# A change to a kernel

A Trainium2 kernel in raw Bass. Each change is traced through the code before it is run; then its result is given, and at the end why.

## The inputs

From the reference program:

~~~python
D_MODEL = 1024
BATCH = 1
SEQ = 512
DEPTH = 2
HEAD_DIM = 64
A_Q_HEADS = 8
A_KV_HEADS = 2
WINDOW = 128
ROPE_DIM = HEAD_DIM // 4
ROPE_THETA = 500000.0
B_HEADS = 4
B_DK = 64
B_DV = 64
C_HEADS = 4
C_DK = 64
C_DV = 64
CONV_WIDTH = 4
CHUNK = 64
D_FF = -(-8 * D_MODEL // (3 * 256)) * 256
D_MIX = A_Q_HEADS * HEAD_DIM + B_HEADS * B_DV + C_HEADS * C_DV
C_CONV_CH = C_HEADS * (2 * C_DK + C_DV)
IN_SIZES = (A_Q_HEADS * HEAD_DIM, A_KV_HEADS * HEAD_DIM, A_KV_HEADS * HEAD_DIM,
            B_HEADS * B_DK, B_HEADS * B_DK, B_HEADS * B_DV, B_HEADS * B_DV,
            C_CONV_CH, C_HEADS * C_DV, C_HEADS, C_HEADS)
D_IN = sum(IN_SIZES)
NORM_EPS = 1e-6
GRID_W = 64
CTX_LEN = 256
A_HEADS = 8
A_HEAD_DIM = 64
ROPE_THETA_2 = 10000.0
Q_BLOCK = 128
B_HEAD_DIM = 128
B_CHUNK = 128
B_CONV = 3
POOL_WINDOWS = (2, 4, 8, 16)
POOL_GROUP = D_MODEL // 4
N_EXPERTS = 16
EC_FACTOR = 2
D_EXPERT = 1024
A_Q = A_HEADS * A_HEAD_DIM
A_KV = A_KV_HEADS * A_HEAD_DIM
def setup_inputs(seed=0):
    out = dict(first_inputs(seed))
    for name, value in second_inputs(seed + 1).items():
        if name != "x":
            out[name + "_2"] = value
    return out
def setup_inputs(seed=0):
    import zlib
    import numpy as np
    out = dict(_drawn_inputs(seed))
    spreads = {}
    factors = {'attn_q_norm': 8.0,
     'attn_k_norm': 8.0,
     'attn_sinks': 8.0,
     'hgrn_out_norm': 5.556,
     'gdn_out_norm': 7.043,
     'ctx_2': 3.091,
     'g_norm1_2': 8.0,
     'g_norm2_2': 6.673,
     'g_qnorm_2': 8.0,
     'g_knorm_2': 8.0,
     'g_hnorm_2': 8.0,
     'g_final_2': 2.965}
    for name, (base, spread) in spreads.items():
        noise = np.random.default_rng([zlib.crc32(name.encode()), seed]).standard_normal(out[name].shape)
        drawn = base * np.exp(spread * noise) if base else spread * noise
        out[name] = __import__('jax').numpy.asarray(drawn.astype(out[name].dtype))
    for name, factor in factors.items():
        out[name] = (out[name] * factor).astype(out[name].dtype)
    return out
~~~

## The kernel

This version passes the check below. Parts that the changes do not touch are left out, as marked.

~~~python
from contextlib import ExitStack
import numpy as np
import concourse.bass as bass
from concourse import mybir
ALU = mybir.AluOpType
ACT = mybir.ActivationFunctionType
F32 = mybir.dt.float32
I32 = mybir.dt.int32
F32R = mybir.dt.float32r
AX = mybir.AxisListType
P = 128
D = 1024
KB = D // P
T = 512
NT = T // P
TC = 256
# ... lines 17 to 24 left out
H1 = 4
LEVELS = (64, 32, 16, 8, 4, 2, 1)
# ... lines 27 to 37 left out
PAD = 8
# ... lines 39 to 42 left out
def constants():
    i = np.arange(P)
    row, col = i[:, None], i[None, :]
# ... lines 46 to 93 left out
    for w in POOLS:
        lo, hi = w // 2, w - 1 - w // 2
        n = np.clip(t + hi, 0, T - 1) - np.clip(t - lo, 0, T - 1) + 1
        pool[f"count{w}"] = np.broadcast_to((1.0 / n)[None, :], (P, T))
    return c, first, even, pool
def packed(tables):
    at, n = {}, 0
    for name, a in tables.items():
        at[name] = (n, n + a.shape[1])
        n += a.shape[1]
    return np.ascontiguousarray(np.concatenate([np.asarray(a, np.float32) for a in tables.values()], 1)), at
def columns(v):
# ... lines 106 to 110 left out
def parameters(a):
    t = {}
    for l in range(2):
        t[f"norm_mix{l}"] = columns(a["norm_mix"][l])
        t[f"norm_ffn{l}"] = columns(a["norm_ffn"][l])
        t[f"ada_b{l}"] = columns(a["ada_b"][l])
# ... lines 117 to 120 left out
        t[f"conv{l}"] = np.concatenate([columns(w) for w in a["gdn_conv_w"][l]], 1)
# ... lines 122 to 124 left out
        t[f"lb{l}"] = columns(a["hgrn_lb_logits"][l])
        t[f"b_mod{l}"] = columns(a["b_mod_2"][l])
        t[f"norm1{l}"] = columns(a["g_norm1_2"][l])
        t[f"norm2{l}"] = columns(a["g_norm2_2"][l])
        t[f"router{l}"] = np.asarray(a["w_router_2"][l]).reshape(KB, P, E).transpose(1, 0, 2).reshape(P, KB * E)
    t["c"] = columns(a["c"][0])
    t["c2"] = columns(a["c_2"][0])
    t["c_ctx"] = columns(a["c_ctx_2"])
    t["gq"] = twice(a["g_qnorm_2"][0])
    t["gk"] = twice(a["g_knorm_2"][0])
    t["conv_e"] = np.concatenate([columns(w) for w in a["w_conv_2"][0]], 1)
    t["b_gate"] = rows(a["b_gate_2"][0])
    t["hnorm"] = columns(a["g_hnorm_2"][0])
    t["s_pool"] = columns(a["s_pool_2"][0])
    t["final"] = columns(a["g_final_2"])
# ... lines 140 to 142 left out
        self.weights, self.layer, self.v, self.cond, self.to = weights, layer, v, cond, to
# ... lines 144 to 160 left out
SIGNALS = {
    "x_in": "DMA: x has landed", "const_in": "DMA: constants, parameters, tables, positions",
    "pos_in": "DMA: the positions again", "stored": "DMA: the output is in DRAM",
    "stage": "an engine is through with a stage",
    "act_step": "ScalarE: its last linked instruction is done", "dve_step": "VectorE: its last linked instruction is done",
    "panel_used": "TensorE: a panel of the ring is free",
    "lb": "VectorE: difference of the bounds' logits", "lb_exp": "ScalarE: its exponential",
    "cond_exp": "ScalarE: exp(-c)", "cond": "VectorE: silu(c), repeated",
    "mod_row": "TensorE: a modulation vector as four rows", "mod_sb": "ScalarE: those rows in SBUF",
    "mod_tr": "TensorE: the rows turned to columns", "mod_ready": "VectorE: a modulation vector as columns",
    "half_used": "TensorE: the upper halves of a panel may be replaced", "hi": "ScalarE: the upper halves of a panel or block", "lo": "VectorE: its lower halves",
    "sq": "ScalarE: squares of a block", "sq_sum": "TensorE: the sums of squares so far",
    "rstd": "ScalarE: reciprocal root of the mean square", "xn": "VectorE: a normalised block",
    "h": "ScalarE: a block of the modulated norm", "lin": "TensorE: a block of a projection",
    "proj": "ScalarE: that block in SBUF", "y": "TensorE: a block of the mixer's output", "y_used": "VectorE: added to x",
    "gn_sq": "ScalarE: squares", "gn_sum": "TensorE: their sums over a head", "gn_rstd": "ScalarE: reciprocal root",
    "gn": "VectorE: a block normalised by head", "gated": "VectorE: times its gate", "trig": "VectorE: angles", "trig_sb": "ScalarE: their sines",
    "rot": "TensorE: the rotated halves", "roped": "VectorE: a block with rope",
    "krep_pad": "VectorE: zeros before the first key",
    "krep": "TensorE: a k head in both halves", "krep_sb": "ScalarE: in SBUF",
    "vt": "TensorE: v by tokens", "vt_sb": "ScalarE: in SBUF",
    "score": "TensorE: a head's scores", "smax": "VectorE: masked, and their maxima", "pexp": "ScalarE: exponentials",
    "w_mixed": "VectorE: a head's output by tokens, normalised", "probT": "TensorE: turned", "probT_sb": "ScalarE: in SBUF",
    "att": "TensorE: a head's output", "e_att": "TensorE: the output of a pair of heads", "e_out": "VectorE: in SBUF",
    "e_recip": "VectorE: reciprocal sums", "e_rows": "TensorE: two heads' reciprocal sums along the free dimension",
# ... lines 186 to 191 stand in the diff
    "b_ds": "TensorE: what a chunk adds", "b_out": "TensorE: the output",
    "conv": "VectorE: a convolved block", "conv_exp": "ScalarE: exp(-x)", "conv_done": "ScalarE: its silu",
    "g_gates": "TensorE: the gates by tokens", "g_gates_sb": "ScalarE: in SBUF, exp(-b), exp(a_log)",
    "g_v": "TensorE: v by tokens", "g_v_raw": "ScalarE: in SBUF", "g_sum": "VectorE: a + dt", "g_ln": "ScalarE: log(1 + exp(-|a|))",
    "g_g": "VectorE: log decays", "g_cum": "TensorE: their sums", "g_cols": "ScalarE: in SBUF",
    "g_rows": "TensorE: a head's sums along the free dimension", "g_eg": "ScalarE: their exponentials",
    "g_diffs": "VectorE: their differences", "g_diff": "VectorE: clamped", "g_decay": "ScalarE: decays",
    "g_kdiff": "VectorE: distance to the chunk's end", "g_kdf": "ScalarE: its decay", "g_brows": "TensorE: a head's beta rows",
    "g_kb": "VectorE: k beta", "g_k": "TensorE: k by tokens", "g_k_sb": "ScalarE: in SBUF",
    "g_score": "TensorE: a head's products", "g_acc": "VectorE: with decay", "g_y": "VectorE: the first level's inverse",
    "g_t": "TensorE: it, turned", "g_t_sb": "ScalarE: in SBUF", "g_al": "VectorE: a level's blocks of two heads",
    "g_x": "TensorE: A T", "g_x_sb": "ScalarE: in SBUF", "g_dy": "TensorE: X^T Y", "g_dt": "TensorE: T X",
    "g_yt": "VectorE: Y of a level", "g_tt": "VectorE: T of a level",
    "g_state": "VectorE: the state before a chunk", "w_att": "TensorE: a head's output by tokens", "g_r": "TensorE: k S", "g_rhs": "VectorE: v - k S",
    "g_vn": "TensorE: T (v - k S)", "g_vn_sb": "ScalarE: in SBUF", "g_ds": "TensorE: the output, and what a chunk adds",
    "gu": "TensorE: a block of gate, then of up", "ff_exp": "ScalarE: silu(gate)", "ff": "VectorE: silu(gate) up",
    "down": "TensorE: a block of the output", "down_x": "VectorE: added to x",
    "ctx_in": "DMA: the context and the layer's tables", "pool_in": "DMA: the pooling tables",
    "lin_c": "TensorE: a block of the context's projection", "proj_c": "ScalarE: in SBUF",
    "m_gates": "TensorE: gates by tokens", "m_raw": "ScalarE: in SBUF", "m_tok": "TensorE: a tile of v or k by tokens",
    "m_tok_sb": "ScalarE: in SBUF", "m_sp": "VectorE: gates with bias", "m_ln": "ScalarE: log(1 + exp(-|f|))",
    "m_lf": "VectorE: log forget gates", "m_b": "TensorE: their sums", "m_b_sb": "ScalarE: in SBUF",
    "m_a": "VectorE: input gates less the sums", "m_rows": "TensorE: a step's row of them, on all partitions",
    "m_cols": "VectorE: a step's exponents", "m_ws": "ScalarE: weights of keys and of the state",
    "m_log": "VectorE: log weights", "m_exp": "ScalarE: weights", "m_qk": "TensorE: q k", "m_w": "VectorE: weighted scores",
    "m_wT": "TensorE: turned", "m_wT_sb": "ScalarE: in SBUF", "m_inter": "TensorE: q against the state",
    "m_num": "TensorE: scores against v", "m_kw": "VectorE: weighted keys", "m_ds": "TensorE: what a step adds",
    "m_state": "VectorE: the state after a step", "m_ss": "VectorE: sums of squares", "m_rs": "ScalarE: reciprocal roots",
    "m_h": "VectorE: normalised output", "m_hT": "TensorE: a head of it by features",
    "r_logits": "TensorE: router logits by experts", "r_raw_sb": "ScalarE: in SBUF", "r_turned": "TensorE: logits by tokens",
    "r_sub": "VectorE: less their maxima", "r_exp": "ScalarE: exponentials",
    "r_tok": "TensorE: h by tokens, half a tile", "r_tok_sb": "ScalarE: in SBUF", "r_aff": "VectorE: affinities",
    "r_affT": "TensorE: turned", "r_affT_sb": "ScalarE: in SBUF", "r_thr": "VectorE: each expert's 64th largest",
    "r_thr_rows": "TensorE: on all partitions", "r_thr_sb": "ScalarE: in SBUF", "r_marks": "VectorE: marks to be counted",
    "r_count": "TensorE: their running counts", "r_pg": "VectorE: a tile's gates by slot", "r_pgT": "TensorE: turned",
    "r_pgT_sb": "ScalarE: in SBUF", "x_sel": "TensorE: a pair's tokens", "x_sel_sb": "ScalarE: in SBUF",
    "e_gate": "TensorE: a pair's gates", "e_up": "TensorE: its ups", "e_exp": "ScalarE: silu(gate)",
    "e_act": "VectorE: silu(gate) up", "aT": "TensorE: turned", "aT_sb": "ScalarE: in SBUF",
# ... lines 230 to 235 stand in the diff
    "m_rs": "g_kdf", "r_exp": "g_ln", "r_affT_sb": "g_cols", "r_thr_sb": "g_k_sb", "e_exp": "ff_exp",
    "m_gates": "g_gates", "m_tok": "b_v", "m_b": "b_kdT", "m_wT": "g_t", "r_tok": "g_v",
    "r_affT": "g_cum", "r_thr_rows": "g_k", "half_used": "g_k", "x_sel": "g_vn",
    "r_raw_sb": "vt_sb", "r_turned": "b_score", "m_rows": "b_score", "m_ds": "b_ds", "m_qk": "g_r", "w_att": "g_r", "m_inter": "g_brows", "m_num": "g_score",
    "m_w": "g_rhs", "m_kw": "g_al",
}
def build(nc, args, out, par):
    a = args
    general, first_t, even_t, pool_t = (packed(t)[1] for t in constants())
    with ExitStack() as ctx:
        sizes = {"ring": RING * PANEL, "consts": general["freq"][1], "stage_tables": pool_t["count16"][1],
                 "params": par["final"][1], "x": KB * T, "h": KB * T, "mix": KB * T, "proj": 23 * T, "work": 15 * T,
# ... lines 248 to 252 left out
        halves_of = place(ctx, "_halves", F32R)
        ring, consts, stage_tables, params = (plain[n] for n in ("ring", "consts", "stage_tables", "params"))
        x, h, mix = (plain[n].rearrange("p (k t) -> p k t", k=KB) for n in ("x", "h", "mix"))
        proj_all, work, small = (plain[n] for n in ("proj", "work", "small"))
        proj = proj_all[:, :].rearrange("p (k t) -> p k t", k=23)
        ps = ctx.enter_context(nc.psum_tensor("ps", [P, 8, 512], F32))
# ... lines 259 to 263 left out
        def table(where, name):
            return stage_tables[:, where[name][0]:where[name][1]]
        def param(name, k=None):
            lo, hi = par[name]
            return params[:, lo:hi] if k is None else params[:, lo + k:lo + k + 1]
        def cut(buffer, start, size, **shape):
            v = buffer[:, start:start + size]
            if not shape:
                return v
            names_ = " ".join(shape)
            return v.rearrange(f"p ({names_}) -> p {names_}", **shape)
        cond = cut(small, 0, 8 * 8, v=8, k=8)
        mod = cut(small, 64, 96, w=2, v=6, k=8)
        coef = cut(small, 160, 32, w=4, k=8)
        stats = small[:, 192:640]
        mixflat = mix.rearrange("p k t -> p (k t)")
        creps = [cut(mixflat, at, KB * 32, k=KB, r=32) for at in (3072, 3328)]
        mod_rows = cut(mixflat, 3584, 512, b=2, n=256)
        creps_late, mod_rows_late = cut(proj_all, 10240, KB * 32, k=KB, r=32), cut(proj_all, 10496, 512, b=2, n=256)
        hflat = h.rearrange("p k t -> p (k t)")
        ones, ident, halves = const("ones"), const("ident"), const("halves")
        def two(buffer, at):
            return cut(buffer, at, 2 * T, b=2, t=T)
        def four(buffer, at):
            return cut(buffer, at, 4 * T, h=4, t=T)
        hbuf = h.rearrange("p k t -> p (k t)")
        sq, rstd = two(work, 1024), two(work, 2048)
        cos_t, sin_t = work[:, 0:T], work[:, T:2 * T]
        rope_a, rope_b = two(work, 3072), two(work, 4096)
        gn_sq, gn_rstd = sq, two(work, 6144)
        out_sq, out_rstd = two(work, 4096), two(work, 5120)
        krep = work[:, 5120:5120 + 2 * 640].rearrange("p (g t) -> p g t", g=2)
        prob = hbuf[:, 0:2048].rearrange("p (i n k) -> p i n k", i=2, n=4)
        probT = cut(hbuf, 2048, 1024, j=8, q=P)
        vtok, w_tok = cut(hbuf, 3072, 512, n=4, f=P), cut(work, 0, 2048, n=4, f=T)
        positions = work[:, 7168:7680].bitcast(I32)
        trig_a, trig_k = work[:, 4096:4608], work[:, 4608:5120]
        conv_dst = two(work, 3072)
# ... lines 302 to 309 stand in the diff
        g_X = four(proj_all, 2048)
        g_vt, g_kdt = cut(proj_all, 4096, 1024, c=4, f=256), cut(proj_all, 5120, 1024, c=4, f=256)
        g_kb = two(proj_all, 9216)
        g_qk, g_L = four(hbuf, 0), four(hbuf, 2048)
        g_al = (four(proj_all, 0), g_L)
        g_eg = two(proj_all, 0)
        g_s = cut(work, 7168, 256, b=2, e=P)
        g_rhs, g_vnew, g_stmp = work[:, 7424:7680], work[:, 6144:6400], cut(work, 6400, 256, b=2, e=P)
        g_g, g_beta, g_gt, g_tot, g_kdf, g_last = (stats[:, 64 + 16 * i:80 + 16 * i] for i in range(6))
        g_sp = stats[:, 160:224]
        x_ctx = cut(proj_all, 0, 2048, k=KB, t=TC)
        hc_lo, hc_hi = cut(work, 0, 2048, k=KB, t=TC), cut(work, 2048, 2048, k=KB, t=TC)
        block_hi = [cut(work, at, 1024, k=KB, n=P) for at in (4096, 5120)]
        e_sq, e_rstd, c_sq = two(proj_all, 14 * T), two(proj_all, 16 * T), cut(proj_all, 10 * T, 2048, k=KB, t=TC)
        c_rstd = cut(proj_all, 18 * T, T, b=2, t=TC)
        e_dst, c_dst = two(proj_all, 16 * T), cut(proj_all, 2 * T, T, b=2, t=TC)
        e_in_sq, e_in_rstd = e_dst, two(proj_all, 14 * T)
        def ctx_proj(i):
            if 2 <= i < 8:
                return work[:, 6144 + (i - 2) * TC:6144 + (i - 1) * TC]
            if i in (1, 10):
                return {1: proj_all[:, 22 * T:22 * T + TC], 10: proj_all[:, 5 * T:5 * T + TC]}[i]
            at = even_t["mask_b"][1] + {0: 0, 8: 1, 9: 2}[i] * TC
            return stage_tables[:, at:at + TC]
        e_krep, e_vtok = cut(hbuf, 0, 1536, g=2, t=768), cut(hbuf, 1536, 768, j=6, f=P)
        e_prob, e_probT = cut(work, 0, 1536, i=2, k=768), cut(work, 1536, 1536, i=2, j=6, q=P)
        e_den = stats[:, 64:96]
        m_kt, m_vt = cut(hbuf, 0, 3072, j=6, f=T), cut(work, 0, 3072, j=6, f=T)
        m_wT, m_z = cut(hbuf, 3072, 1024, i=8, t=P), cut(work, 3072, 1024, i=8, e=P)
        m_h = cut(work, 4096, 2048, j=4, f=T)
        m_wt_raw, m_kw, m_tmp = (cut(proj_all, 1024 * i, 1024, i=8, t=P) for i in range(3))
        m_raw = stats[:, 336:432]
        m_ig, m_lf, m_b, m_a, m_tot = (cut(stats, 96 + 48 * i, 48, d=2, n=24) for i in range(5))
        (m_n, m_prev, m_M, m_end, m_neg, m_wi, m_floor, m_ws, m_dec, m_rs, m_rm, m_am, m_u, m_v) = (
            stats[:, 336 + 8 * i:344 + 8 * i] for i in range(14))
        r_aff, r_gt, r_eq, r_sel, r_slot, r_tmp = (cut(stats, 64 * i, 64, n=4, e=E) for i in range(6))
        r_top, r_need, r_max, r_thr = stats[:, 384:392], stats[:, 392:408], stats[:, 408:412], stats[:, 412:428]
        r_affT, r_thr_rows, r_raw = two(work, 6144), work[:, 7168:7296], work[:, 7296:7424]
        h_tok, sel = cut(mixflat, 0, 4096, n=4, f=D), cut(work, 0, 4096, n=4, c=D)
        r_pg, x_sel, e_act = work[:, 6144:7168], cut(work, 4096, 1024, k=KB, c=P), work[:, 5120:6144]
        r_pgT, y_store = cut(hbuf, 0, 4096, i=8, t=T), cut(proj_all, 0, 8192, i=8, d=D)
        e_actT, e_tmp = cut(proj_all, 8192, 1024, k=KB, c=P), proj_all[:, 9216:10240]
# ... lines 352 to 362 left out
        def by_rows(w, rows_, half):
            for k0 in range(0, rows_, 4):
                k1 = min(k0 + 4, rows_)
# ... lines 366 to 394 left out
        for s, blocks in enumerate(EVEN_PANELS):
            if s in (2, 3):
                modulation_panels(PLANS["even"][s:s + 1])
            lo, hi = blocks[0] * P, min(blocks[-1] * P + P, 2832)
            for b in blocks:
                even_blocks.append((len(panels), b * P - lo, min(P, 2832 - b * P)))
            by_columns(a["w_in_even"][0][:, lo:hi], hi - lo)
# ... lines 402 to 419 left out
        def ff_high(k):
            if 4 <= k < 20:
                return (mix if k < 12 else h)[:, (k - 4) % 8, :]
            at = {0: 4096, 1: 4608, 2: 0, 3: 512, 20: 3072, 21: 3584}[k]
            return work[:, at:at + T]
        def even_block(s):
            n, at, width = even_blocks[s]
# ... lines 427 to 436 left out
            def link(ins):
                count[0] += 1
                ins.then_inc(sem[name], 1)
                eng.wait_ge(sem[name], count[0])
# ... lines 441 to 451 left out
        def _(pe):
            due = Due(sem)
            at, free, splits = [0], [0], [0]
            def mm(o, lhsT, rhs, start, stop, signal=None, **kw):
                i = pe.matmul(o, lhsT, rhs, start=start, stop=stop, **kw)
                if signal:
                    i.then_inc(sem[signal], 1)
                elif free[0]:
                    i.then_inc(sem["panel_used"], free[0])
                    free[0] = 0
# ... lines 462 to 474 left out
            def halved_panel():
                w = panel()
                pe.wait_ge(*due("lo"))
# ... lines 478 to 527 left out
            def project_halved(blocks, rhs, tail=0, signal="lin", used="proj"):
                width_ = blocks + (tail > 0)
                for m in range(width_):
# ... lines 531 to 538 left out
                    for k in range(KB):
                        if m == 0:
                            pe.wait_ge(*due("lo"))
# ... lines 542 to 545 left out
            def project_in():
# ... lines 547 to 555 left out
                for i, b in enumerate(PROJ_ORDER):
# ... lines 557 to 565 left out
                    for k in range(KB):
                        if i == 0:
                            pe.wait_ge(*due("lo"))
# ... lines 569 to 583 left out
            def project_out(gated):
# ... lines 585 to 590 left out
                for k in range(KB):
                    pe.wait_ge(*due("lo", 2 if gated and k == 4 else 1))
# ... lines 593 to 628 left out
            def windows(l):
# ... lines 630 to 639 left out
                def scores(hd):
                    q = slice(hd % 2 * 64, hd % 2 * 64 + 64)
# ... lines 642 to 663 left out
                scores(0)
                scores(1)
                mod_turn(0, 6)
                for hd in range(8):
                    if hd < 6:
                        scores(hd + 2)
# ... lines 670 to 680 left out
            def chunk_turns(src, n, banks, signal):
                for b in range(n):
                    for c in range(NT):
                        turn(ps[:, banks + c // 2, (c % 2 * 2 + b) * P:(c % 2 * 2 + b) * P + P],
                             src[:, b, c * P:c * P + P], signal if b == n - 1 and c == NT - 1 else None)
            def hgrn(l):
                chunk_turns(proj[:, 10:12, :], 2, 4, "b_v")
                for n in range(len(LEVELS) + 1):
# ... lines 689 to 711 stand in the diff
                pe.wait_ge(*due("b_kdT_sb"))
                pe.wait_ge(*due("b_acc", 0))
                for c in range(NT):
                    pe.wait_ge(*due("b_state"))
                    cs = slice(c * P, c * P + P)
                    for b in range(2):
# ... lines 718 to 725 stand in the diff
                               True, True, "b_ds" if b else None)
                mm(ps[:, 5, 0:P], ident, ident, True, True, "b_out")
            def delta(l):
                for c in range(NT):
                    turn(ps[:, 7, c * 8:c * 8 + 8], proj[0:8, 22, c * P:c * P + P], "g_gates" if c == NT - 1 else None, 8)
                chunk_turns(proj[:, 18:20, :], 2, 4, "g_v")
                head_sum(0, gn_sq, 6)
                pe.wait_ge(*due("g_g"))
                mm(ps[:, 7, 64:80], const("upto"), g_g, True, True)
                mm(ps[:, 7, 96:112], ones, g_g, True, True, "g_cum")
                for hd in range(H1):
                    for c in range(NT):
                        mm(ps[:, hd, c * P:c * P + P], g_g[:, hd * 4 + c:hd * 4 + c + 1].to_broadcast([P, P]),
                           const("upto"), True, True, "g_rows" if c == NT - 1 else None)
                pe.wait_ge(*due("g_eg", H1))
                pe.wait_ge(*due("g_diffs", H1))
                for hd in range(H1):
                    for c in range(NT):
                        mm(ps[:, hd, c * P:c * P + P], g_beta[:, hd * 4 + c:hd * 4 + c + 1].to_broadcast([P, P]),
                           ident, True, True, "g_brows" if c == NT - 1 else None)
# ... lines 746 to 749 left out
                for n in range(2):
                    if n == 0:
                        pe.wait_ge(*due("g_kb"))
                    for hd in range(H1):
                        r = slice(hd % 2 * 64, hd % 2 * 64 + 64)
# ... lines 755 to 760 left out
                pe.wait_ge(*due("g_acc", H1))
# ... lines 762 to 766 left out
                for hd in range(H1):
# ... lines 768 to 771 left out
                pe.wait_ge(*due("g_t_sb", H1))
                for n, s in enumerate(reversed(LEVELS[:-1])):
                    last = s == LEVELS[0]
                    for half in range(2):
                        pe.wait_ge(*due("g_al"))
                        for hd in (2 * half, 2 * half + 1):
                            for c in range(NT):
                                cs = slice(c * P, c * P + P)
                                mm(ps[:, hd, cs], g_al[n % 2][:, hd, cs], g_T[:, hd, cs], True, True,
# ... lines 781 to 783 left out
                    for half in range(2):
                        for hd in (2 * half, 2 * half + 1):
                            pe.wait_ge(*due("g_x_sb"))
                        for hd in (2 * half, 2 * half + 1):
                            if half:
                                pe.wait_ge(*due("g_yt"))
                            for c in range(NT):
                                cs = slice(c * P, c * P + P)
                                mm(ps[:, 4 + hd % 2, cs], g_X[:, hd, cs], g_Y[:, hd, cs], True, True,
                                   "g_dy" if c == NT - 1 else None)
                        if not last:
                            if n == half == 0:
                                pe.wait_ge(*due("gn"))
                            for hd in (2 * half, 2 * half + 1):
                                if half:
                                    pe.wait_ge(*due("g_tt"))
                                for c in range(NT):
                                    cs = slice(c * P, c * P + P)
                                    mm(ps[:, 6 + hd % 2, cs], g_Y[:, hd, cs], g_X[:, hd, cs], True, True,
                                       "g_dt" if c == NT - 1 else None)
                    pe.wait_ge(*due("g_yt", 2))
                    if not last:
                        pe.wait_ge(*due("g_tt", 2))
                for c in range(NT):
                    cs = slice(c * P, c * P + P)
                    pe.wait_ge(*due("g_state"))
                    for b in range(2):
                        mm(ps[:, 0, b * P:b * P + P], g_kb[:, b, cs], g_s[:, b, :], True, True, "g_r" if b else None)
                    pe.wait_ge(*due("g_rhs"))
                    for hd in range(H1):
                        mm(ps[:, 1, hd * 64:hd * 64 + 64], g_Y[:, hd, cs], g_rhs[:, hd * 64:hd * 64 + 64],
                           True, True, "g_vn" if hd == H1 - 1 else None)
                    pe.wait_ge(*due("g_vn_sb"))
                    for b in range(2):
                        for s in range(2):
                            r = slice(s * 64, s * 64 + 64)
                            mm(ps[r, 2 + b, cs], g_s[:, b, r], proj[:, 14 + b, cs], True, False)
                            mm(ps[r, 2 + b, cs], g_vnew[:, b * P + s * 64:b * P + s * 64 + 64], g_qk[:, 2 * b + s, cs],
# ... lines 822 to 825 left out
            def swiglu():
                for jj in range(FB // 2):
                    if jj >= 2:
                        pe.wait_ge(*due("ff", 2))
                    for s in range(2):
                        w = halved_panel()
                        for j in range(2):
                            for k in range(KB):
                                if jj == s == j == 0:
                                    pe.wait_ge(*due("lo"))
# ... lines 836 to 839 left out
                for half in range(2):
                    if half:
                        pe.wait_ge(*due("ff", 2))
                    for k0 in range(0, FB, 4):
                        w = halved_panel()
                        for k in range(k0, min(k0 + 4, FB)):
                            if half == 0:
                                pe.wait_ge(*due("lo"))
# ... lines 848 to 856 left out
            def project_even():
# ... lines 858 to 868 left out
                for i, b in enumerate(EVEN_ORDER):
# ... lines 870 to 873 left out
                    lo, hi = w[:, :, at_:at_ + width], block_hi[i % 2][:, :, 0:width]
                    if i >= 4:
                        pe.wait_ge(*due("proj"))
                    pe.wait_ge(*due("lo", 6 if i == 0 else 1 + KB if i == 2 else 1))
                    for k in range(KB):
                        if i == 0 and k >= 5:
                            pe.wait_ge(*due("lo"))
# ... lines 881 to 918 left out
            def attention():
# ... lines 920 to 929 left out
                def scores(i):
# ... lines 931 to 1033 left out
            def experts(l):
# ... lines 1035 to 1085 left out
                def pair(banks, lhs, signal, arriving=()):
# ... lines 1087 to 1214 left out
        def _(act):
# ... lines 1216 to 1221 left out
            def to(signal, ins):
                ins.then_inc(sem[signal], 1)
# ... lines 1224 to 1271 left out
            def norm(x_, h_, scale, shift, hi=None):
# ... lines 1273 to 1281 left out
                to("rstd", f(rstd[:, 0, 0:t], rstd[:, 1, 0:t], ACT.Exp, scale=-0.5))
                for k in range(KB):
                    act.wait_ge(*due("xn"))
                    to("h", f(h_[:, k, :], h_[:, k, :], ACT.Identity, scale=scale[:, k:k + 1],
                              bias=0.0 if shift is None else shift[:, k:k + 1]))
                    if hi is not None:
# ... lines 1288 to 1293 left out
            def sigmoid(signal, o, v):
                link(f(o, v, ACT.Exp, scale=-1.0))
                link(f(o, o, ACT.Ln, bias=1.0))
                to(signal, f(o, o, ACT.Exp, scale=-1.0))
            def project_in():
                def root(n):
# ... lines 1300 to 1303 left out
                    link(f(r, ps[:, 4 + n % 2, :], ACT.Ln, scale=1.0 / 64 if HEAD_BLOCKS[n] < 5 else 1.0, bias=EPS))
                    to("gn_rstd", f(r, r, ACT.Exp, scale=-0.5))
                act.preload_act_table_set("silu_and_others")
                for i, b in enumerate(PROJ_ORDER):
# ... lines 1308 to 1347 left out
            def windows(l):
# ... lines 1349 to 1354 left out
                def exponentials(hd):
                    act.wait_ge(*due("smax"))
                    pr, o = prob[:, hd % 2, :, :], 24 * (hd % 2)
                    for n in range(NT):
                        f(pr[:, n, :], pr[:, n, :], ACT.Exp, bias=stats[:, o + 4 + n:o + 5 + n],
                          accum_out=stats[:, o + 8 + n:o + 9 + n])
                    to("pexp", f(stats[:, o + 12:o + 16], stats[:, o + 4:o + 8], ACT.Exp, bias=param(f"sinks{l}", hd)))
# ... lines 1362 to 1370 left out
                act.wait_ge(*due("mod_row"))
                to("mod_sb", f(mod_rows[:, i % 2, :], ps[:, bank, 0:256], ACT.Copy))
            def features_out():
                for b in range(4):
                    act.wait_ge(*due("att"))
                    f(mix[:, b, :], ps[:, b, :], ACT.Copy)
            def hgrn():
                act.wait_ge(*due("b_v"))
# ... lines 1379 to 1386 stand in the diff
                link(f(b_e, b_cum, ACT.Exp))
                to("b_decay", f(b_d, b_d, ACT.Exp, scale=-1.0))
                link(f(stats[:, 32:40].rearrange("p (b c) -> p b c", b=2),
                       b_cum.rearrange("p b (c t) -> p b c t", c=4)[:, :, :, P - 1], ACT.Exp))
                row_out(3, 7)
                act.wait_ge(*due("b_kdT"))
                to("b_kdT_sb", f(b_kdt, ps[:, 4:6, :].rearrange("p b (c f) -> p (b c) f", c=2), ACT.Copy))
                act.wait_ge(*due("b_out"))
                f(mix[:, 4:6, :], ps[:, 0:2, :], ACT.Copy)
            def delta(l):
                act.wait_ge(*due("g_gates"))
                link(f(g_sp[:, 0:32], ps[:, 7, 0:32], ACT.Copy))
                sp = g_sp[:, 0:32].rearrange("p (c g h) -> p c g h", c=4, g=2)
                beta = g_beta.rearrange("p (h c) -> p c h", c=4)
                link(f(beta, sp[:, :, 0, :], ACT.Exp, scale=-1.0))
                to("g_gates_sb", f(stats[:, 40:44], param(f"a_log{l}"), ACT.Exp))
                head_square(0, mix[:, 4, :], gn_sq)
                act.wait_ge(*due("g_sum"))
                link(f(g_kdf, g_g, ACT.Abs))
                link(f(g_kdf, g_kdf, ACT.Exp, scale=-1.0))
# ... lines 1407 to 1414 left out
                for s in range(2):
                    r = slice(64 * s, 64 * s + 64)
                    i = f(g_last[r, 0:8].rearrange("p (b c) -> p b c", b=2),
                          ps[r, 7, 96:112].rearrange("p (b s c) -> p b s c", b=2, s=2)[:, :, s, :], ACT.Exp)
                    link(i)
                to("g_cols", f(stats[:, 44:48], stats[:, 40:44], ACT.Copy))
                for hd in range(H1):
                    r = slice(hd % 2 * 64, hd % 2 * 64 + 64)
                    act.wait_ge(*due("g_rows"))
                    to("g_eg", f(g_eg[r, hd // 2, :], ps[r, hd, :], ACT.Exp))
                act.wait_ge(*due("g_diff"))
                to("g_decay", f(g_L, g_L, ACT.Exp))
                act.wait_ge(*due("g_kdiff"))
                to("g_kdf", f(g_kdf, g_kdf, ACT.Exp))
# ... lines 1429 to 1435 left out
                for hd in range(H1):
                    act.wait_ge(*due("g_t"))
                    to("g_t_sb", f(g_T[:, hd, :], ps[:, hd, :], ACT.Copy))
                for _ in LEVELS[:-1]:
                    for hd in range(H1):
# ... lines 1441 to 1477 left out
            def norms_even():
                def root(sums, r, tmp):
                    link(f(tmp, sums, ACT.Ln, scale=1.0 / D, bias=EPS))
                    to("rstd", f(r, tmp, ACT.Exp, scale=-0.5))
                def blocks(h_, hi, scale, shift, k):
                    act.wait_ge(*due("xn"))
                    link(f(h_[:, k, :], h_[:, k, :], ACT.Identity, scale=scale[:, k:k + 1], bias=shift[:, k:k + 1]))
# ... lines 1485 to 1678 left out
            act.dma_start(stage_tables[:, 0:first_t["band0"][1]], a["first"]).then_inc(sem["const_in"], 16)
# ... lines 1680 to 1728 left out
        def _(dve):
# ... lines 1730 to 1732 left out
            def to(signal, ins):
                ins.then_inc(sem[signal], 1)
# ... lines 1735 to 1740 left out
            def conditions(name):
# ... lines 1742 to 1745 left out
                at = 0
                for g, cols in enumerate(groups):
                    for w, col in enumerate(cols):
                        link(tt(cond[:, at, :], cond[:, at, :], param(col), ALU.mult))
                        i = dve.tensor_copy(reps[g][:, :, 32 * w // len(cols):32 * (w + 1) // len(cols)],
                                            cond[:, at, :].unsqueeze(2).to_broadcast([P, KB, 32 // len(cols)]))
                        at += 1
                to("cond", i)
            def mod_column(plan, n, late=False):
                vec = plan[n]
                dve.wait_ge(*due("mod_tr"))
                at = (6 + n % 2, 256) if late else (2 + n % 2, 0)
                turned = ps[:, at[0], at[1]:at[1] + 256].rearrange("p (j r) -> p j r", j=2)
                for w, dst in enumerate(vec.to):
# ... lines 1760 to 1768 left out
            def lower(hi, v):
                dve.wait_ge(*due("hi"))
                to("lo", tt(rounded(v), v, rounded(hi), ALU.subtract))
# ... lines 1772 to 1775 left out
            def norm(x_, h_, hi=None):
                t = x_.shape[2]
                dve.wait_ge(*due("rstd"))
                for k in range(KB):
                    to("xn", tt(h_[:, k, :], x_[:, k, :], rstd[:, 0, 0:t], ALU.mult))
                    if hi is not None and k >= 2:
                        lower(hi[:, k - 2, :], h_[:, k - 2, :])
                if hi is not None:
                    for k in (KB - 2, KB - 1):
                        lower(hi[:, k, :], h_[:, k, :])
            def rope_tables(l):
# ... lines 1787 to 1796 left out
                link(ts(k_, k_, magic, None, ALU.subtract))
# ... lines 1798 to 1805 left out
            def windows(l):
                to("krep_pad", dve.memset(krep[:, :, 0:P], 0.0))
                def maxima(hd):
# ... lines 1809 to 1811 left out
                    tt(pr[:, 0:1, :], s[:, 0:1, :], table(first_t, "band0").unsqueeze(1), ALU.add)
                    link(tt(pr[:, 1:4, :], s[:, 1:4, :], table(first_t, "band").unsqueeze(1).to_broadcast([P, 3, 256]),
# ... lines 1814 to 1816 left out
                def normalise(hd):
                    o = 24 * (hd % 2)
                    dve.wait_ge(*due("w_att"))
                    to("w_mixed", tt(w_tok[:, :, hd * 64:hd * 64 + 64],
                                     ps[:, 6 + hd % 2, :].rearrange("p (n e) -> p n e", n=4)[:, :, hd // 4 * 64:hd // 4 * 64 + 64],
                                     stats[:, o + 16:o + 20].unsqueeze(2).to_broadcast([P, 4, 64]), ALU.mult))
                conditions(f"layer{l}")
                maxima(0)
                for hd in range(8):
                    if hd < 7:
                        if hd >= 1:
                            dve.wait_ge(*due("probT"))
                        maxima(hd + 1)
                    if hd == 0:
                        columns_out(l, 0, 6)
                    if hd:
                        normalise(hd - 1)
                    o = 24 * (hd % 2)
# ... lines 1835 to 1840 stand in the diff
                vec = PLANS[f"layer{l}"][i]
                dve.wait_ge(*due("mod_tr"))
                turned = ps[:, bank, 256:512].rearrange("p (j g r) -> p g j r", j=2, g=4)
                for w, dst in enumerate(vec.to):
                    ins = tt(mod[:, dst, vec.v, :].rearrange("p (g j) -> p g j", j=2), turned[:, :, :, 16 * w],
                             param(vec.bias)[:, vec.v * KB:vec.v * KB + KB].rearrange("p (g j) -> p g j", j=2), ALU.add)
                to("mod_ready", ins)
            def coefficients(l):
                dve.wait_ge(*due("mod_ready", 6))
# ... lines 1850 to 1855 left out
            def gated_out(b, at, gain, gate, rstd_):
                m = mix[:, at + b, :]
# ... lines 1858 to 1861 left out
            def lower_bounds():
                lb, rest = stats[:, 232:234], stats[:, 236:238]
                link(tt(lb, param("lb0"), param("lb1"), ALU.subtract))
                to("lb", ts(lb, lb, 60.0, -60.0, ALU.min, ALU.max))
                dve.wait_ge(*due("lb_exp"))
                inverse_of_one_plus(lb)
                link(ts(rest, lb, -1.0, 1.0, ALU.mult, ALU.add))
            def hgrn(l):
                z, q = proj[:, 8:10, :], proj[:, 6:8, :]
                for b in range(2):
                    link(dve.tensor_tensor_scan(b_cum[:, b, :], table(first_t, "resets"), log_f[:, b, :], 0.0,
                                                ALU.mult, ALU.add))
# ... lines 1874 to 1899 stand in the diff
                    gather(n - 1)
                    if n in (3, 6):
                        columns_out(l, n // 3, 7)
                gather(len(LEVELS))
                c = blocks_of(b_cum, P)
                to("b_qd", tt(blocks_of(b_d, P), c, c[:, :, P - 1:P].to_broadcast([P, 8, P]), ALU.subtract))
                dve.wait_ge(*due("b_decay"))
                link(tt(b_e, q, b_e, ALU.mult))
                to("b_kd", tt(b_d, z, b_d, ALU.mult))
                to("b_state", dve.memset(b_s, 0.0))
                for c in range(NT - 1):
                    dve.wait_ge(*due("b_ds"))
                    link(tt(b_tmp, ps[:, 4, 0:256].rearrange("p (b e) -> p b e", b=2),
                            halves.unsqueeze(1).to_broadcast([P, 2, P]), ALU.mult))
                    for b in range(2):
                        i = stt(out=b_s[:, b, :], in0=b_s[:, b, :], scalar=stats[:, 32 + 4 * b + c:33 + 4 * b + c],
# ... lines 1916 to 1978 left out
            def delta(l):
# ... lines 1980 to 1985 left out
                to("g_sum", tt(hc(g_g), sp[:, :, 1, :].rearrange("p c h -> p h c"),
                               param(f"dt{l}").unsqueeze(2).to_broadcast([P, 4, 4]), ALU.add))
# ... lines 1988 to 1990 left out
                to("g_g", tt(hc(g_g), hc(g_g), stats[:, 40:44].unsqueeze(2).to_broadcast([P, 4, 4]), ALU.mult))
                dve.wait_ge(*due("g_v_raw"))
                for c in range(NT):
                    v = g_vt[:, c, :].rearrange("p (h e) -> p h e", h=4)
                    i = tt(v, v, hc(g_beta)[:, :, c:c + 1].to_broadcast([P, 4, 64]), ALU.mult)
# ... lines 1996 to 2004 left out
                dve.wait_ge(*due("g_diffs", H1))
# ... lines 2006 to 2018 left out
                dve.wait_ge(*due("g_acc", 2 * H1))
# ... lines 2020 to 2040 left out
                dve.wait_ge(*due("g_t_sb", H1))
                columns_out(l, 4, 4)
                columns_out(l, 5, 5)
                for n, s in enumerate(levels):
                    if n:
                        dve.wait_ge(*due("g_x", H1))
# ... lines 2047 to 2055 left out
                dve.wait_ge(*due("g_yt", H1 * len(LEVELS[:-1])))
# ... lines 2057 to 2178 left out
            def project_even():
                plan = PLANS["even"]
                scale = float(np.float32(P ** -0.5))
# ... lines 2182 to 2227 left out
            def mlstm():
# ... lines 2229 to 2250 left out
                for step in range(6):
                    tiles = (step, M_BACK[step])
                    dve.wait_ge(*due("m_rows"))
                    rows_ = ps[:, 0:2, :].rearrange("p b (i s) -> p (b i) s", i=4)
# ... lines 2255 to 2396 left out
            def pooling():
                pad = cut(work, 0, 8 * (T + 2 * PAD), i=8, t=T + 2 * PAD)
                link(dve.memset(pad, 0.0))
                for g, w in enumerate(POOLS):
# ... lines 2401 to 2409 left out
                    lo = PAD - w // 2
# ... lines 2411 to 2504 left out
~~~

## The check

Each version is built for the chip and then run in the instruction-level simulator with its race detector on. The run must end, and the outputs must be finite and agree with the reference within bounds. A version can fail by a data race, a semaphore race, a deadlock, NaN or inf, wrong values, a read of memory that it has not written, or a refusal by the build. The simulator fills memory that was never written with NaN and refuses most reads of bytes that still belong to an earlier tile.

## Change 1, to the kernel above

~~~diff
--- before.py
+++ after.py
@@ -186,6 +186,7 @@
     "gate_exp": "ScalarE: exp(-gate)",
     "b_z": "VectorE: clamped logits", "b_ez": "ScalarE: exp(-z)", "b_f": "VectorE: forget gates", "b_lf": "ScalarE: their logs",
     "b_qk": "VectorE: a level's q and k", "b_score": "TensorE: a head's scores", "b_acc": "VectorE: taken where they hold",
+    "b_far": "TensorE: scores between the halves of a chunk", "b_far_sb": "ScalarE: in SBUF",
     "b_diff": "VectorE: distance to the level's middle", "b_decay": "ScalarE: its decay", "b_qd": "VectorE: distance to the chunk's end",
     "b_v": "TensorE: v by tokens", "b_v_sb": "ScalarE: in SBUF", "b_kd": "VectorE: decayed q and k",
     "b_kdT": "TensorE: k by tokens", "b_kdT_sb": "ScalarE: in SBUF", "b_state": "VectorE: the state before a chunk",
@@ -230,6 +231,7 @@
     "e_down": "TensorE: a pair's output", "y_sb": "ScalarE: in SBUF", "pooled": "VectorE: a pooled group",
 }
 TAKES = {
+    "b_far": "b_v", "b_far_sb": "b_v_sb",
     "gated": "b_z",
     "e_recip": "e_out", "e_att": "g_r", "e_rows": "g_r", "m_sp": "b_z", "m_cols": "b_f", "m_log": "b_diff", "m_ss": "b_qd", "r_sub": "g_diff",
     "m_raw": "b_ez", "m_ln": "b_lf", "m_b_sb": "g_gates_sb", "m_ws": "b_decay", "m_exp": "g_decay", "hi": "g_decay",
@@ -302,8 +304,9 @@
         in_sq, in_rstd, rope_tmp = two(work, 3072), proj[:, 10:12, :], work[:, 7168:7680]
         log_f = two(work, 4096)
         b_cum, b_e, b_d = (two(hbuf, 1024 * i) for i in range(3))
-        b_q, b_k = (two(hbuf, 3072), two(work, 5632)), (two(work, 0), two(work, 6656))
-        b_at = four(work, 1024)
+        b_qk = (two(hbuf, 3072), two(work, 0))
+        b_near, b_far = (cut(work, at, 1024, s=2, g=8, t=64) for at in (1024, 2048))
+        b_mask = cut(proj_all, 0, 7 * 64, n=7, t=64)
         b_vt, b_kdt = cut(work, 3072, 1024, c=4, f=256), cut(work, 4096, 1024, c=4, f=256)
         b_s, b_tmp = cut(work, 5120, 256, b=2, e=P), cut(work, 5376, 256, b=2, e=P)
         g_A, g_T, g_Y = (four(work, 2048 * i) for i in range(3))
@@ -689,23 +692,27 @@
                     pe.wait_ge(*due("b_qk"))
                     if n == 1:
                         pe.wait_ge(*due("b_v_sb"))
+                    if n == 3:
+                        pe.wait_ge(*due("b_far_sb"))
+                    elif n >= 2:
+                        pe.wait_ge(*due("b_acc"))
+                    q, k = (proj[:, 6:8, :], proj[:, 8:10, :]) if n == 0 else (b_qk[n % 2], b_qk[n % 2])
                     for pair in range(2):
-                        for i in (n * H1 + 2 * pair, n * H1 + 2 * pair + 1):
-                            if i >= 7:
-                                pe.wait_ge(*due("b_acc"))
-                        q = proj[:, 6 + pair, :] if n == 0 else b_q[n % 2][:, pair, :]
-                        k = proj[:, 8 + pair, :] if n == 0 else b_k[n % 2][:, pair, :]
                         for c in range(NT):
-                            cs = slice(c * P, c * P + P)
-                            for s in range(2):
-                                r = slice(s * 64, s * 64 + 64)
-                                mm(ps[:, (n * H1 + 2 * pair + s) % 7, cs], k[r, cs], q[r, cs], True, True,
-                                   "b_score" if c == NT - 1 else None)
+                            for j in range(1 if n == 1 else 2):
+                                lo = c * P + 64 * j
+                                at = lo + 64 if n == 1 else lo
+                                for s in range(2):
+                                    r = slice(s * 64, s * 64 + 64)
+                                    last = pair == s == 1 and c == NT - 1 and (n == 1 or j)
+                                    mm(ps[64 * j:64 * j + 64, n % 2 * 2 + s, pair * 256 + c * 64:pair * 256 + c * 64 + 64],
+                                       k[r, pair, lo:lo + 64], q[r, pair, at:at + 64], True, True,
+                                       ("b_far" if n == 1 else "b_score") if last else None)
                     if n % 3 < 2:
                         mod_panels(l, 1 + n // 3, n % 3 * 2, 7)
                     else:
                         mod_turn(1 + n // 3, 7)
-                pe.wait_ge(*due("b_acc", 7))
+                pe.wait_ge(*due("b_acc", 2))
                 pe.wait_ge(*due("b_kd"))
                 chunk_turns(b_d, 2, 4, "b_kdT")
                 mod_turn(3, 7)
@@ -718,8 +725,12 @@
                         for s in range(2):
                             r = slice(s * 64, s * 64 + 64)
                             mm(ps[r, b, cs], b_s[:, b, r], b_e[:, b, cs], True, False)
-                            mm(ps[r, b, cs], b_vt[:, c, b * P + s * 64:b * P + s * 64 + 64], b_at[:, 2 * b + s, cs],
-                               False, True)
+                            for j in range(2):
+                                rows_ = slice(64 * j, 64 * j + 64)
+                                mm(ps[r, b, c * P + 64 * j:c * P + 64 * j + 64],
+                                   b_vt[rows_, c, b * P + s * 64:b * P + s * 64 + 64], b_near[rows_, s, b * 4 + c, :], False, j == 0)
+                            mm(ps[r, b, c * P + 64:c * P + P], b_vt[0:64, c, b * P + s * 64:b * P + s * 64 + 64],
+                               b_far[0:64, s, b * 4 + c, :], False, True)
                     if c < NT - 1:
                         for b in range(2):
                             mm(ps[:, 4, b * P:b * P + P], b_kdt[:, c, b * P:b * P + P], b_vt[:, c, b * P:b * P + P],
@@ -1379,8 +1390,10 @@
                 to("b_v_sb", f(b_vt, ps[:, 4:6, :].rearrange("p b (c f) -> p (b c) f", c=2), ACT.Copy))
                 for n in range(len(LEVELS)):
                     act.wait_ge(*due("b_diff"))
-                    link(f(b_d, b_d, ACT.Abs))
-                    to("b_decay", f(b_e, b_d, ACT.Exp, scale=-1.0))
+                    to("b_decay", f(b_e, b_d, ACT.Exp))
+                    if n == 1:
+                        act.wait_ge(*due("b_far"))
+                        to("b_far_sb", f(b_far[0:64, :, :, :].rearrange("p s g t -> p s (g t)"), ps[0:64, 2:4, :], ACT.Copy))
                     if n in (2, 5):
                         row_out(1 + n // 3, 7)
                 act.wait_ge(*due("b_qd"))
@@ -1835,6 +1848,10 @@
                     dve.wait_ge(*due("pexp"))
                     link(tt(stats[:, o + 16:o + 20], stats[:, o + 8:o + 12], stats[:, o + 12:o + 16], ALU.add))
                     link(dve.reciprocal(stats[:, o + 16:o + 20], stats[:, o + 16:o + 20]))
+                    if hd == 6:
+                        for n, name in enumerate(("ident",) + tuple(f"level{s}" for s in LEVELS[1:])):
+                            m = table(first_t, name) if n else ident
+                            tt(b_mask[:, n, :], m[:, 0:64], m[:, 64:P], ALU.add)
                 normalise(7)
                 due("probT", 2)
             def columns_out(l, i, bank):
@@ -1874,26 +1891,30 @@
                 to("b_qk", dve.memset(stats[:, 60:61], 0.0))
                 def blocks_of(v, n):
                     return v.rearrange("p b (j t) -> p (b j) t", t=n)
+                def halves_of(v, t):
+                    return v.rearrange("p b (j u t) -> p (b j) u t", u=2, t=t)
                 def difference(s):
-                    c = blocks_of(b_cum, 2 * s)
-                    to("b_diff", tt(blocks_of(b_d, 2 * s), c, c[:, :, s - 1:s].to_broadcast([P, T // s, 2 * s]), ALU.subtract))
+                    c, d = halves_of(b_cum, s), halves_of(b_d, s)
+                    middle = c[:, :, 0, s - 1:s].to_broadcast([P, T // s, s])
+                    tt(d[:, :, 0, :], middle, c[:, :, 0, :], ALU.subtract)
+                    to("b_diff", tt(d[:, :, 1, :], c[:, :, 1, :], middle, ALU.subtract))
                 def gather(n):
-                    name = f"level{LEVELS[n - 1]}" if n else None
-                    for hd in range(H1):
-                        dve.wait_ge(*due("b_score"))
-                        s = ps[:, (n * H1 + hd) % 7, :].rearrange("p (c t) -> p c t", c=4)
-                        o = b_at[:, hd, :].rearrange("p (c t) -> p c t", c=4)
-                        if name is None:
-                            to("b_acc", tt(o, s, ident.unsqueeze(1).to_broadcast([P, 4, P]), ALU.mult))
-                        else:
-                            m = table(first_t, name).bitcast(I32).unsqueeze(1).to_broadcast([P, 4, P])
-                            to("b_acc", dve.copy_predicated(o, m, s))
-                    dve.wait_ge(*due("b_acc", H1))
+                    if n == 1:
+                        return
+                    dve.wait_ge(*due("b_score"))
+                    s = ps[:, n % 2 * 2:n % 2 * 2 + 2, :].rearrange("p s (g t) -> p (s g) t", t=64)
+                    o = b_near.rearrange("p s g t -> p (s g) t")
+                    if n == 0:
+                        to("b_acc", tt(o, s, b_mask[:, 0:1, :].to_broadcast([P, 16, 64]), ALU.mult))
+                    else:
+                        to("b_acc", dve.copy_predicated(o, b_mask[:, n - 1:n, :].bitcast(I32).to_broadcast([P, 16, 64]), s))
+                    dve.wait_ge(*due("b_acc"))
                 difference(LEVELS[0])
                 for n in range(1, len(LEVELS) + 1):
                     dve.wait_ge(*due("b_decay"))
-                    tt(b_q[n % 2], q, b_e, ALU.mult)
-                    to("b_qk", tt(b_k[n % 2], z, b_e, ALU.mult))
+                    e, o = halves_of(b_e, LEVELS[n - 1]), halves_of(b_qk[n % 2], LEVELS[n - 1])
+                    tt(o[:, :, 1, :], halves_of(q, LEVELS[n - 1])[:, :, 1, :], e[:, :, 1, :], ALU.mult)
+                    to("b_qk", tt(o[:, :, 0, :], halves_of(z, LEVELS[n - 1])[:, :, 0, :], e[:, :, 0, :], ALU.mult))
                     dve.wait_ge(*due("b_qk", 2 if n == 1 else 1))
                     if n < len(LEVELS):
                         difference(LEVELS[n])
~~~

### Trace

1. Inventory, in diff order.
- `SIGNALS` gains `b_far`, `b_far_sb`. `TAKES` puts them on the semaphores of `b_v` and `b_v_sb`.
- Buffers: `b_q`, `b_k`, `b_at` go. `b_qk` is hbuf 3072–4096 and work 0–1024, `b_near` is work 1024–2048, `b_far` is work 2048–3072, `b_mask` is proj_all 0–448.
- TensorE `hgrn`: scores become 64×64 blocks in banks 0,1 (even n) or 2,3 (odd n). n = 1 becomes the far block. The `b_acc` waits change.
- TensorE output: one K=128 product becomes two near products and one far product.
- ScalarE: `Abs` goes, and the far copy is added at n = 1.
- VectorE `windows`: masks are built at hd 6.
- VectorE `hgrn`: halves, differences, one `gather` per level, none for n = 1.

2. Are the shared semaphores counted alike? On `b_v` TensorE adds one at the end of `chunk_turns` and one at the last n = 1 matmul. ScalarE waits `b_v`, later `b_far`: two for two. On `b_v_sb` ScalarE adds twice, and TensorE waits at n == 1 and n == 3. `TAKES` is wholly printed: only `m_tok` shares `b_v`, and nothing else shares `b_v_sb`. Each semaphore has one incrementing engine, and ScalarE consumes the first increment before it waits for the second.

3. Do `b_score` and `b_acc` balance? `last = pair == s == 1 and c == NT - 1 and (n == 1 or j)` is true once per n. So `b_score` rises for n = 0,2,…,7: seven. `gather` returns at n == 1 and otherwise waits once: seven. It raises `b_acc` seven times. TensorE waits at n = 2,4,5,6,7 (`elif n >= 2`, with 3 taken by the other branch), five, then `due("b_acc", 2)`: seven.

4. Do those waits protect the banks? n = 2 rewrites banks 0,1 after `b_acc` 1 = gather(0), the reader of 0,1. n = 3 rewrites banks 2,3 after `b_far_sb`, the ScalarE copy. n = 4 waits 2 = gather(2). n = 5 waits 3 = gather(3), which read 2,3. n = 6 waits 4 = gather(4), and n = 7 waits 5 = gather(5). The output in banks 0,1 and the turns in 4,5 follow all seven. Banks 4,5 held v, and `b_v_sb` is waited for at n = 1. When ScalarE reads 2,3, VectorE is at banks 0,1. TensorE also adds bank 7 only.

5. Can VectorE overwrite `b_qk[1]` at n = 3 while TensorE still reads it for n = 1? The old guard was `b_score` in the gather one trip earlier, and gather(1) now returns at once. VectorE at n = 3 waits for the third `b_decay`. ScalarE sends the third after `act.wait_ge(*due("b_far"))` of its trip n = 1, and `b_far` rides on the last matmul of n = 1, with matmuls completing in order. So the third `b_decay` implies that read is over. At n = 4, `b_qk[0]` was last read at n = 2, and gather(2) in trip 3 waited for its score. At n = 5, gather(3) in trip 4 does the same.

6. First write of work 0 at n = 1: work 0–2048 was `w_tok`. VectorE writes it after the first `b_decay`, which follows ScalarE's wait for `b_v`, a TensorE turn queued after the attention products. The wait chain covers it. hbuf 3072 (`vtok`) follows later still, in trip 2. `b_far` goes to work 2048–3072, which overlaps neither `b_vt` (3072) nor `b_near`.

7. Is there a cycle? ScalarE holds at `b_far` in trip 1 until TensorE ends n = 1. TensorE there needs the memset's `b_qk`, the second `b_qk` (from `b_decay` 1), and `b_v_sb`, all earlier. The `mod_turn` that would need `row_out` comes only in trip n = 2 of TensorE, after `b_far`. The body of `mod_panels` is left out. In the printed lines there is no cycle.

8. Signs without `Abs`. `b_cum` sums log forget gates, so it falls within a chunk. The first half gets `middle - c` ≤ 0 and the second `c - middle` ≤ 0: both equal the old −|d|. Shapes: T//s blocks over both b; at s = 64 [P, 8, 64], at s = 1 [P, 512, 1]. The two writes cover all of `b_d`. The first `tt` raises no signal, but VectorE is FIFO and the second carries `b_diff`, the same form as the two products before `b_qk`. The function name `halves_of` hides an outer one inside `hgrn` only; no printed line there needs the outer one.

9. Does one buffer for q and k give right scores? For level s the lower halves hold k·e and the upper q·e. A 64×64 product also meets k·k or q·q pairs, which are finite and lie outside the mask. At level 64 the far product takes keys `lo:lo+64` and queries `lo+64`, exactly the valid pairs. For n ≥ 2, mask index n−1 names `LEVELS[n-1]`: n = 2 takes 32, n = 7 takes 1. Folding columns 0–63 onto 64–127 keeps each partition's own half, as levels ≤ 32 never cross it. The sum of 1 and 0 is a nonzero word as I32.

10. Does `b_mask` destroy live data? Proj block 0 held the first attention heads' queries. At hd 6, `maxima(7)` has already run, so VectorE has seen the scores of head 7, issued after those of heads 0 and 1. Later `g_eg` takes proj_all 0, but it needs `g_rows`, hence `g_g`, which VectorE sends after `hgrn`. The masks have many linked VectorE waits between them and gather(0), so the read is not a bare back-to-back one.

11. Layout. The PSUM column is pair·256 + c·64, so g = pair·4 + c; `b_near` and `b_far` have [s][g][t], and 8·64 = 512 makes (s g) one stride. The output reads `b*4 + c` with b the pair, and v at b·128 + s·64. `b_far` is written on partitions 0–63 only and read on `0:64` only, so no unwritten half is met. Every copy from PSUM is on VectorE or ScalarE, with fp32.

12. Accumulation: the state product has start True on 128 columns. It clears the bits of bank b in quadrants r and sets those of cs. The j = 0, j = 1 and far products come without start and add, and no other start falls between them in those quadrants. The stop flags differ by half; the Trainium skill's PSUM page says the last flag has no effect on the chip.

13. Could row tiles collide? The j = 0 product uses rows 0–63, j = 1 rows 64–127, and both write bank b, quadrants r. The PSUM page warns that writes of different row tiles into one bank and quadrant may coincide and raise a collision. The score products avoid this, since bank and row tile both follow s. The output products do not, and no semaphore parts them. They do stand in one TensorE queue, where matmuls start and complete in program order. Whether the detector treats same-queue writes as unordered across row tiles is not shown. This stays open as the one real doubt.

14. Weighing: counts, bank reuse, buffer reuse, masks and layout all close on printed lines. The riskiest new access is the n = 3 write of `b_qk[1]`, closed by ScalarE's `act.wait_ge(*due("b_far"))` ahead of the third `b_decay`. The row-tile pair of step 13 is the only way seen to a failure, as a bank conflict. The forecast is a pass.

Verdict before the run: it passes the check (chance of passing: 77 in 100).

### Result

The version failed with a data race.

~~~text
PsumBankConflict: PSUM bank conflict (core 0): PE WRITE(ps) and the earlier PE WRITE(ps) both use PSUM bank 0, partitions 0-31, and nothing orders them: the earlier instruction is PE instruction #1210 and engine PE is only synchronized with PE instructions through #1206. PSUM collision: two Tensor Engine matmuls from different row tiles (stationary operands at SBUF partitions 0 and 64, tiling mode 64x64) write the same PSUM bank quadrant (partitions 0-63 and 0-63) without ordering. The PE array runs different row tiles of one tiling mode concurrently; on trn2 this is NRT error 1004 (PSUM_COLLISION) at 4 or more fp32 columns per matmul and silently wrong sums at 1-2 columns.
Prior Instruction I-2627 :  PE Matmult out=[dt.float32@ps_set:[[4096, 64], [1, 64]]] in=[dt.float32@work_set+1024:[[7680, 64], [1, 64]], dt.float32@work_set+3072:[[7680, 64], [1, 64]]] start_tensor_calc=False stop_tensor_calc=True tile_size=(64, 64) tile_position=(0, 0) 
Current Instruction I-2628 :  PE Matmult out=[dt.float32@ps_set+64:[[4096, 64], [1, 64]]] in=[dt.float32@work_set+492544:[[7680, 64], [1, 64]], dt.float32@work_set+494592:[[7680, 64], [1, 64]]] start_tensor_calc=False stop_tensor_calc=False tile_size=(64, 64) tile_position=(64, 0) 
~~~

## Trying a fix

Step 13 found this fault: I-2627 is the near product with j = 0 at tile (0, 0), I-2628 that with j = 1 at (64, 0), both into bank 0. The far product follows at rows 0-63. Keeping every output product's row tile at 0 cures both pairs.

~~~diff
--- before.py
+++ after.py
@@ -726,10 +726,8 @@
                             r = slice(s * 64, s * 64 + 64)
                             mm(ps[r, b, cs], b_s[:, b, r], b_e[:, b, cs], True, False)
-                            for j in range(2):
-                                rows_ = slice(64 * j, 64 * j + 64)
-                                mm(ps[r, b, c * P + 64 * j:c * P + 64 * j + 64],
-                                   b_vt[rows_, c, b * P + s * 64:b * P + s * 64 + 64], b_near[rows_, s, b * 4 + c, :], False, j == 0)
-                            mm(ps[r, b, c * P + 64:c * P + P], b_vt[0:64, c, b * P + s * 64:b * P + s * 64 + 64],
-                               b_far[0:64, s, b * 4 + c, :], False, True)
+                            mm(ps[r, b, c * P:c * P + 64], b_vt[0:64, c, b * P + s * 64:b * P + s * 64 + 64],
+                               b_near[0:64, s, b * 4 + c, :], False, True)
+                            mm(ps[r, b, c * P + 64:c * P + P], b_vt[:, c, b * P + s * 64:b * P + s * 64 + 64],
+                               b_far[:, s, b * 4 + c, :], False, True)
                     if c < NT - 1:
                         for b in range(2):
@@ -1923,4 +1921,6 @@
                         columns_out(l, n // 3, 7)
                 gather(len(LEVELS))
+                dve.tensor_copy(b_far.rearrange("p s g t -> p (s g t)")[64:P, :],
+                                b_near.rearrange("p s g t -> p (s g t)")[64:P, :])
                 c = blocks_of(b_cum, P)
                 to("b_qd", tt(blocks_of(b_d, P), c, c[:, :, P - 1:P].to_broadcast([P, 8, P]), ALU.subtract))
~~~

The upper queries now take one K = 128 product: far scores on partitions 0-63, copied near scores on 64-127. The copy follows gather(7)'s `b_acc` wait and precedes `b_state`, for which TensorE waits. No count changes, and the unused half of `b_far` needs no space. All output row tiles start at 0, as in the state product, which raised no message before I-2627. The risks are the mix of K = 64 with K = 128 in one bank, and a later hidden fault. Chance of passing: 84 in 100.

The patched version stopped with an error in the simulator.

~~~text
RuntimeError: I-2628: start=False matmul into ps outside an open accumulation group in that PSUM bank (none started, already stopped, or the data belongs to another group): missing start=True?
~~~

### A second try, on top of the first

The run shows no bank conflict any more: the first fault is gone, and one that it hid shows. The message refuses I-2628, a `start=False` matmul outside an open group. The state product opens a group over the 128 columns `cs`. The near product for columns 0-63 of the chunk adds to it with stop True, kept from `j == 0`, and so closes it. The product for columns 64-127, third in line and the refused one, then finds it already stopped. Change 1 set this off by its stop of `j == 0`, after which two more products followed. A repair can leave the group open until its last product. Giving each half its own state product does so: every group starts and stops on the same 64 columns, the form that the kernel used on 128.

~~~diff
--- before.py
+++ after.py
@@ -725,7 +725,8 @@
                         for s in range(2):
                             r = slice(s * 64, s * 64 + 64)
-                            mm(ps[r, b, cs], b_s[:, b, r], b_e[:, b, cs], True, False)
+                            mm(ps[r, b, c * P:c * P + 64], b_s[:, b, r], b_e[:, b, c * P:c * P + 64], True, False)
                             mm(ps[r, b, c * P:c * P + 64], b_vt[0:64, c, b * P + s * 64:b * P + s * 64 + 64],
                                b_near[0:64, s, b * 4 + c, :], False, True)
+                            mm(ps[r, b, c * P + 64:c * P + P], b_s[:, b, r], b_e[:, b, c * P + 64:c * P + P], True, False)
                             mm(ps[r, b, c * P + 64:c * P + P], b_vt[:, c, b * P + s * 64:b * P + s * 64 + 64],
                                b_far[:, s, b * 4 + c, :], False, True)
~~~

Each half is now a closed sequence, start then stop, with no other start between. The second start clears the bits of the bank's written quadrants but keeps the data of columns 0-63, which nothing adds to again. Every product still starts at row 0, and no signal or buffer changes. The risk left is a further hidden fault after the hgrn output, or wrong values from masks or the copied half; both seem less likely than a pass. Chance of passing: 86 in 100.

The patched version passed the check.

The run confirms the patched version in the simulator; it was not run on a chip. The patch cures the fault: the output products of all halves start at row 0. It gives up the split by row tile for the upper queries, which contract over 128 rows again, and adds a VectorE copy and a second state product. Stop False on the lower near product was not tried. No other printed place shows the slip.

## Why change 1 failed

The rule is on the Trainium skill's PSUM page: different row tiles may not write one bank at the same time, and software must order them. Before the change the one product over all rows of `b_vt[:, c, ...]` had no second row tile. A run of the failing version on a chip should fail too: the page measured error 1004 at 4 or more fp32 columns, and here there are 64.

The second fault is the simulator's rule: as this kernel calls them, a matmul with start False needs a group still open in its bank, and a stop on part of the columns ends the group for the rest. On the chip, by the same page, the last flag has no observable effect. So the first try already removed the fault that a chip would meet, and the second answers only the simulator's rule.

The trace in hindsight. Step 13 found the exact pair, then let it go on "They do stand in one TensorE queue, where matmuls start and complete in program order." It assumed that this order keeps two writes apart in time. The TensorE page gives matmuls of distinct row groups starts about 4 ns apart, running concurrently, so ordered starts and ends still overlap. That settled the case from the printed `b_vt[rows_, ...]` and `ps[r, b, ...]`.

Step 13 also treated the matter as what the detector would think, though the page describes the chip. Step 14 then forecast a pass over a doubt left open.

Step 12 passed the stop flags on the chip's behaviour alone. The check also refuses a matmul after its group's stop, as the run of the first try showed. The patched version ends each group on the columns that it started.

The new score products are safe as step 13 says. The recounts in steps 3 to 5 hold.

To carry over. When matmuls take their operands from different row tiles, as partitions 0–63 and 64–127 are here, check whether they write the same PSUM bank and quadrant with nothing that orders them. One TensorE queue's program order does not keep different row tiles of one tiling mode apart. For the simulator, check also that no product with start False follows the stop of its group.
